# A change to a kernel

A Trainium2 kernel in raw Bass. Each change is traced through the code before it is run; then its result is given, and at the end why.

## The inputs

From the reference program:

~~~python
D_MODEL = 1024
BATCH = 1
SEQ = 1024
DEPTH = 2
GRID_W = 64
CTX_LEN = 256
RMS_EPS = 1e-6
DN_HEADS = 4
DN_DK = 128
DN_DV = 128
DN_CHUNK = 64
QKV_CONV = 3
SC_WIDTH = 512
SC_CONV = 3
DN_QK_W = DN_HEADS * DN_DK
DN_V_W = DN_HEADS * DN_DV
QKV_W = 2 * DN_QK_W + DN_V_W
C_GATE = QKV_W
C_ALPHA = C_GATE + DN_V_W
C_BETA = C_ALPHA + 2 * DN_HEADS
C_SC = C_BETA + 2 * DN_HEADS
IN0_COLS = C_SC + 3 * SC_WIDTH
MIX0_WIDTH = DN_V_W + SC_WIDTH
ATT_HEADS = 16
ATT_KV_HEADS = 4
GQA_GROUP = ATT_HEADS // ATT_KV_HEADS
ATT_HD = 64
WINDOW = 128
Q_BLOCK = 128
ROPE_BASE = 10000.0
IN1_COLS = (ATT_HEADS + 2 * ATT_KV_HEADS) * ATT_HD
MIX1_WIDTH = ATT_HEADS * ATT_HD
N_GROUPS = 4
EXPERTS_PER_GROUP = 8
N_EXPERTS = N_GROUPS * EXPERTS_PER_GROUP
TOP_K = 2
D_EXPERT = 512
MOE_BLOCK = 128
N_EVEN = (DEPTH + 1) // 2
N_ODD = DEPTH // 2
kernel_name = 'hybrid_deltanet_shortconv_swa_hmoe_prefix_dit'
F32 = jnp.float32
_drawn_inputs = setup_inputs
def setup_inputs(seed: int = 0) -> dict:
    key = jax.random.key(seed)
    ks = jax.random.split(key, 24)
    D = D_MODEL
    def nrm(k, shape, fan):
        return jax.random.normal(k, shape, F32) * (fan ** -0.5)
    def std(k, shape):
        return jax.random.normal(k, shape, F32)
    dt = jnp.exp(jax.random.uniform(ks[13], (N_EVEN, 2, DN_HEADS), F32,
                                    minval=math.log(1e-3), maxval=math.log(1e-1)))
    return {
        'x': std(ks[0], (BATCH, SEQ, D)),
        'c': std(ks[1], (BATCH, D)),
        'ctx': std(ks[2], (BATCH, CTX_LEN, D)),
        'c_ctx': std(ks[3], (D,)),
        'ada_w': nrm(ks[4], (DEPTH, D, 6 * D), D),
        'ada_b': 0.02 * std(ks[5], (DEPTH, 6 * D)),
        'norm_mix': 1.0 + 0.1 * std(ks[6], (DEPTH, D)),
        'norm_ffn': 1.0 + 0.1 * std(ks[7], (DEPTH, D)),
        'norm_final': 1.0 + 0.1 * std(ks[8], (D,)),
        'ab_w_in': nrm(ks[9], (N_EVEN, D, IN0_COLS), D),
        'ab_conv_qkv': nrm(ks[10], (N_EVEN, QKV_CONV, QKV_W), QKV_CONV),
        'ab_conv_sc': nrm(ks[11], (N_EVEN, SC_CONV, SC_WIDTH), SC_CONV),
        'ab_a_log': jnp.log(jax.random.uniform(ks[12], (N_EVEN, 2, DN_HEADS), F32, minval=1.0, maxval=16.0)),
        'ab_dt_bias': dt + jnp.log(-jnp.expm1(-dt)),
        'ab_out_norm': 1.0 + 0.1 * std(ks[14], (N_EVEN, DN_DV)),
        'ab_w_out': nrm(ks[15], (N_EVEN, MIX0_WIDTH, D), MIX0_WIDTH),
        'at_w_in': nrm(ks[16], (N_ODD, D, IN1_COLS), D),
        'at_sink': 0.5 * std(ks[17], (N_ODD, ATT_HEADS)),
        'at_w_out': nrm(ks[18], (N_ODD, MIX1_WIDTH, D), MIX1_WIDTH),
        'moe_w_group': nrm(ks[19], (DEPTH, D, N_GROUPS), D),
        'moe_w_expert': nrm(ks[20], (DEPTH, D, N_EXPERTS), D),
        'moe_w1': nrm(ks[21], (DEPTH, N_EXPERTS, D, D_EXPERT), D),
        'moe_w3': nrm(ks[22], (DEPTH, N_EXPERTS, D, D_EXPERT), D),
        'moe_w2': nrm(ks[23], (DEPTH, N_EXPERTS, D_EXPERT, D), D_EXPERT),
    }
def setup_inputs(seed=0):
    import zlib
    import numpy as np
    out = dict(_drawn_inputs(seed))
    spreads = {}
    factors = {'at_sink': 8.0}
    for name, (base, spread) in spreads.items():
        noise = np.random.default_rng([zlib.crc32(name.encode()), seed]).standard_normal(out[name].shape)
        drawn = base * np.exp(spread * noise) if base else spread * noise
        out[name] = jnp.asarray(drawn.astype(out[name].dtype))
    for name, factor in factors.items():
        out[name] = (out[name] * factor).astype(out[name].dtype)
    return out
~~~

## The kernel

This version passes the check below. Parts that the changes do not touch are left out, as marked.

~~~python
from contextlib import ExitStack, contextmanager
import numpy as np
import concourse.bass as bass
import concourse.mybir as mybir
F32 = mybir.dt.float32
I32 = mybir.dt.int32
U32 = mybir.dt.uint32
ACT = mybir.ActivationFunctionType
ALU = mybir.AluOpType
AX = mybir.AxisListType
P = 128
D = 1024
KC = D // P
SEQ, CTX = 1024, 256
TOK = SEQ + CTX
NT = TOK // P
CT = CTX // P
LT = SEQ // P
EPS = 1e-6
NH = 4
W0 = NH * P
ATT_H, ATT_KV, HD = 16, 4, 64
ATT_COLS = (ATT_H + 2 * ATT_KV) * HD
WIN = 128
GROUPS, PER = 4, 8
NE = GROUPS * PER
# ... lines 27 to 35 left out
def primed(n):
    return n + PRIME
PADTOK = TOK + 4
LAT0 = CTX + 2
SPANS = ((0, CTX), (CTX, 512), (CTX + 512, 512))
class Steps:
    def __init__(self, eng, sem, per=0):
        self.eng, self.sem, self.per, self.base, self.n = eng, sem, per, 0, 0
    def at(self, i):
        self.base, self.n = i * self.per, 0
    def link(self, ins):
        self.n += 1
        ins.then_inc(self.sem, 1)
        self.eng.wait_ge(self.sem, primed(self.base + self.n))
    def end(self):
        assert self.n == self.per, f"{self.n} links in a pass, not {self.per}"
class Kernel:
    def __init__(self, nc, dram):
        self.nc, self.dram, self.ids = nc, dram, 0
        self.scopes, self.sems, self.unprimed = [], [], []
    @contextmanager
    def scope(self):
        with ExitStack() as stack:
            self.scopes.append(stack)
            self.sems.append([])
            yield stack
            self.scopes.pop()
        if sems := self.sems.pop():
            self.nc.clear_and_free_semaphores(sems)
    def sb(self, name, shape, dt=F32):
        self.ids += 1
        return self.scopes[-1].enter_context(self.nc.sbuf_tensor(f"{name}_{self.ids}", list(shape), dt))
    def sem(self, name, start=PRIME):
        self.ids += 1
        sem = self.nc.alloc_semaphore(f"{name}_{self.ids}")
        self.sems[-1].append(sem)
        if start:
            self.unprimed.append(sem)
        return sem
    def block(self):
        for sem in self.unprimed:
            self.nc.gpsimd.sem_inc(sem, PRIME)
# ... lines 78 to 83 stand in the diff
    nc, dr = k.nc, k.dram
    Q, NW = 4, 512
    GR = MODS * D // (Q * NW)
    RQ = range(Q)
    c = k.sb("c", [P, 2, KC])
    sc = k.sb("silu_c", [P, KC, 2])
    w = k.sb("ada_w", [P, KC, Q * NW])
    rows, bias, norms = k.sb("rows", [P, GR, NW]), k.sb("bias", [P, GR, NW]), k.sb("norms", [P, NW])
    c_in, c_silu, consts_in = k.sem("c_in", 0), k.sem("c_silu", 0), k.sem("consts_in", 0)
    w_in = [k.sem(f"ada_w_in{j}", 0) for j in range(KC)]
    piece_used = k.sem("piece_used", 0)
    run_taken, scaled, rows_out, h_in = k.sem("run_taken", 0), k.sem("scaled", 0), k.sem("rows_out", 0), k.sem("h_in", 0)
    scales = [((1 + 3 * n) * D // NW + half, n, half) for n in range(2) for half in range(2)]
    scales = {(run // Q, run % Q): (n, half) for run, n, half in scales}
# ... lines 98 to 100 left out
    def _(sp):
        sp.dma_start(c[:, 0, :], dr["c_ctx"].rearrange("(p j) -> p j", p=P)).then_inc(c_in, 16)
        sp.dma_start(c[:, 1, :], dr["c"].rearrange("a (p j) -> (a p) j", p=P)).then_inc(c_in, 16)
        src = dr["ada_w"].rearrange("l (p j) (g n) -> l g p j n", p=P, g=GR)
        for g in range(GR):
            for j in range(KC):
                if g:
                    sp.wait_ge(piece_used, (g - 1) * KC + j + 1)
                sp.dma_start(w[:, j, :], src[l, g, :, j, :]).then_inc(w_in[j], 16)
    if l == 0:
        @block.gpsimd
        def _(pool):
            pool.dma_start(k.eye[:], dr["const_eye"]).then_inc(h_in, 16)
            pool.dma_start(k.tri[:], dr["const_tri"].rearrange("d p n -> p d n")).then_inc(h_in, 16)
            pool.dma_start(k.H[:, 0:CT, :], dr["ctx"].rearrange("b (t p) d -> p (b t) d", p=P)).then_inc(h_in, 16)
            pool.dma_start(k.H[:, CT:NT, :], dr["x"].rearrange("b (t p) d -> p (b t) d", p=P)).then_inc(h_in, 16)
# ... lines 117 to 120 left out
    def _(pe):
        pe.wait_ge(c_silu, 1)
        for g in range(GR):
# ... lines 124 to 127 left out
            for j in range(KC):
                pe.wait_ge(w_in[j], (g + 1) * 16)
                for q in RQ:
                    mm = pe.matmul(bank(g, q)[32 * q:32 * q + 2, :], sc[:, j, :],
                                   w[:, j, q * NW:(q + 1) * NW], start=(j == 0), stop=(j == KC - 1))
                mm.then_inc(piece_used, 1)
    @block.scalar
    def _(act):
# ... lines 136 to 138 left out
        for v in range(2):
            for q in RQ:
                act.dma_start(bias[32 * q + v:32 * q + v + 1], b[q]).then_inc(consts_in, 16)
            for (g, q), (n, half) in scales.items():
                act.dma_start(norms[32 * q + v:32 * q + v + 1, :],
                              dr[("norm_mix", "norm_ffn")[n]][l:l + 1, half * NW:(half + 1) * NW]).then_inc(consts_in, 16)
# ... lines 145 to 151 left out
    def _(dve):
        dve.wait_ge(consts_in, 16 * 16)
        for g in range(GR):
            dve.wait_ge(piece_used, (g + 1) * KC)
            for q in RQ:
                on = slice(32 * q, 32 * q + 2)
                nc.vector.tensor_tensor(rows[on, g, :], bank(g, q)[on, :], bias[on, g, :], ALU.add).then_inc(run_taken, 1)
            for q in RQ:
                if (g, q) in scales:
                    on = slice(32 * q, 32 * q + 2)
                    dve.wait_ge(run_taken, Q * g + q + 1)
                    nc.vector.scalar_tensor_tensor(out=rows[on, g, :], in0=rows[on, g, :], scalar=1.0,
                                                   in1=norms[on, :], op0=ALU.add, op1=ALU.mult).then_inc(scaled, 1)
# ... lines 165 to 171 stand in the diff
    S = k.sb("shift_rows", [P, 2, D])
    sq = k.sb("squares", [P, 3, D])
    rstd = k.sb("rstd", [P, NT])
    a = [k.sb(f"a{u}", [P, D]) for u in range(2)]
    rows_in, sumsq_ready, a_ready = k.sem("rows_in"), k.sem("sumsq_ready"), k.sem("a_ready")
    a_turned, aT_ready = k.sem("a_turned"), k.sem("aT_ready")
    a_stored = [k.sem(f"a_stored{u}") for u in range(2)]
    order, mean_ready, root_ready = k.sem("dve_order"), k.sem("mean_ready"), k.sem("root_ready")
    dve_sums, rstd_ready = k.sem("dve_sums"), k.sem("rstd_ready")
    moe = logits is not None
    NL = GROUPS + NE
    if moe:
        wr = k.sb("w_route", [P, KC, NL])
        fT = k.sb("fT", [P, 2, KC, P])
        logits_ready, logits_taken = k.sem("logits_ready"), k.sem("logits_taken")
    block = k.block()
    def passes(eng, body):
        if first == 0:
            body(0, 0, 0)
        with eng.Fori(1, NT // 2) as i:
            body(i, i if first == 0 else i - 1, 1)
    @block.sync
    def _(sp):
# ... lines 195 to 200 stand in the diff
            sp.dma_start(wr[:, :, GROUPS:],
                         dr["moe_w_expert"][l].rearrange("(j p) n -> p j n", p=P)).then_inc(rows_in, 16)
            def body(i, n, v):
                for u in range(2):
# ... lines 205 to 207 left out
            for u in range(2):
                sp.wait_ge(a_stored[u], primed(8 * (NT - first)))
    @block.scalar
    def _(act):
        for n, t in enumerate(t for t in range(first, NT) if t % 3 != 2):
# ... lines 213 to 216 left out
        nc.scalar.activation(rstd[:, first:], rstd[:, first:], ACT.Sqrt).then_inc(root_ready, 1)
        def body(i, n, v):
            for u in range(2):
# ... lines 220 to 222 left out
                for half in range(2):
                    src = k.bank[2 * u + half][:].rearrange("p (c q) -> p c q", c=4)
                    if moe:
                        dst = fT[:, u, 4 * half:4 * half + 4, :]
                    else:
                        dst = aT[:, 4 * half:4 * half + 4, ds(i * (2 * P) + u * P, P)]
                    nc.scalar.copy(dst, src).then_inc(aT_ready, 1)
        passes(act, body)
    @block.vector
    def _(dve):
        mine = [t for t in range(first, NT) if t % 3 == 2]
        for n, t in enumerate(mine):
# ... lines 235 to 239 left out
        dve.wait_ge(sumsq_ready, primed(NT - first - len(mine)))
        nc.vector.tensor_scalar(rstd[:, first:], rstd[:, first:], 1.0 / D, EPS, ALU.mult, ALU.add).then_inc(mean_ready, 1)
        dve.wait_ge(root_ready, primed(1))
        nc.vector.reciprocal(rstd[:, first:], rstd[:, first:]).then_inc(rstd_ready, 1)
        dve.wait_ge(rstd_ready, primed(1))
        dve.wait_ge(rows_in, primed(16 * (2 * len(vs) + 2 * moe)))
        st = Steps(dve, order, 2)
        def body(i, n, v):
# ... lines 248 to 258 left out
            if moe:
                for u in range(2):
                    dve.wait_ge(logits_ready, primed(2 + 2 * n + u + 1))
                    nc.vector.tensor_copy(logits[:, ds(i * 2 + u - first, 1), :].rearrange("p a e -> p (a e)"),
# ... lines 263 to 265 left out
    def _(pe):
# ... lines 267 to 269 left out
        def body(i, n, v):
            pe.wait_ge(aT_ready, primed(4 * n))
            for u in range(2):
                pe.wait_ge(a_ready, primed(2 * n + u + 1))
                for c in range(KC):
# ... lines 275 to 277 left out
            if moe:
                pe.wait_ge(logits_taken, primed(2 * n))
                for u in range(2):
                    pe.wait_ge(aT_ready, primed(4 * n + 2 * u + 2))
                    for c in range(KC):
                        mm = pe.matmul(k.bank[4 + u][:, 0:NL], fT[:, u, c, :], wr[:, c, :],
                                       start=(c == 0), stop=(c == KC - 1))
                    mm.then_inc(logits_ready, 1)
        passes(pe, body)
def project0(k, aT):
    nc, dr = k.nc, k.dram
    PARTS = 7
# ... lines 290 to 292 left out
    w = [k.sb(f"w{j}", [P, KC, P]) for j in range(PARTS)]
    wab = k.sb("w_ab", [P, KC, 4 * NH])
# ... lines 295 to 300 left out
    ones, zero = k.sb("ones", [P, P]), k.sb("zero", [P, D])
    zero_set, cleared = k.sem("zero_set"), k.sem("cleared", 0)
    r = k.sb("inv_norm", [P, 2, 512])
    w_in = [k.sem(f"w_in{j}") for j in range(PARTS)]
# ... lines 305 to 307 left out
    z_ready = [k.sem(f"z_ready{s}") for s in range(2)]
    z_copied = [k.sem(f"z_copied{s}") for s in range(2)]
# ... lines 310 to 313 left out
    y_ready, y_stored = k.sem("y_ready"), k.sem("y_stored", 0)
    bt_free = k.sem("bt_free")
    turn_taken, bt_stored = k.sem("turn_taken"), k.sem("bt_stored", 0)
    order, root_ready = k.sem("dve_order"), k.sem("root_ready")
# ... lines 318 to 324 left out
    def _(sp):
        sp.dma_start(wab[:], dr["ab_w_in"][0, :, ALPHA:SC].rearrange("(j p) n -> p j n", p=P)).then_inc(wab_in, 16)
        src = dr["ab_w_in"][0].rearrange("(j p) n -> p j n", p=P)
        for j in range(PARTS):
            sp.dma_start(w[j][:], src[:, :, COLS[j]:COLS[j] + P]).then_inc(w_in[j], 16)
# ... lines 330 to 335 left out
        with sp.Fori(1, NH) as h:
            for j in range(PARTS):
                sp.wait_ge(z_ready[j % 2], primed((h - 1) * CNT[j % 2] + use(j) + 1))
                sp.dma_start(w[j][:], src[:, :, ds(h * P + COLS[j], P)]).then_inc(w_in[j], 16)
    def store_channels(eng, part, h):
        out = dr["heads"][part]
        eng.dma_start(out[0:CT, :, ds(h * P, P)].rearrange("t p n -> p t n"),
                      z[:, 0:CTX].rearrange("p (t n) -> p t n", n=P)).then_inc(y_stored, 16)
        eng.dma_start(out[CT:NT, :, ds(h * P, P)].rearrange("t p n -> p t n"),
                      z[:, LAT0:LAT0 + SEQ].rearrange("p (t n) -> p t n", n=P)).then_inc(y_stored, 16)
    @block.gpsimd
    def _(pool):
# ... lines 348 to 351 left out
        pool.dma_start(more, zero[:].unsqueeze(1).to_broadcast([P, MAXP - 2 * NT, D])).then_inc(cleared, 16)
        with pool.Fori(0, NH) as h:
            for n, part in enumerate((0, 1)):
                pool.wait_ge(y_ready, primed(h * 2 + n + 1))
                store_channels(pool, part, h)
            for n, part in enumerate((2, 3)):
# ... lines 358 to 366 left out
    def _(pe):
        pe.wait_ge(wab_in, primed(16))
        pe.wait_ge(ones_set, primed(1))
        for t in range(NT):
            for j in range(KC):
# ... lines 372 to 375 left out
        def part(h, j):
            s = j % 2
            pe.wait_ge(w_in[j], primed((h + 1) * 16))
            pe.wait_ge(z_copied[s], primed(h * COPIED[s] + use(j)))
# ... lines 380 to 384 left out
            mm.then_inc(z_ready[s], 1)
# ... lines 386 to 395 left out
        def turns(h, n):
            if n == 0:
                pe.wait_ge(y_ready, primed(h * 2 + 2))
# ... lines 399 to 420 left out
    def _(act):
# ... lines 422 to 424 left out
        def raw(h, j, dst):
            s = j % 2
            act.wait_ge(z_ready[s], primed(h * CNT[s] + use(j) + 1))
# ... lines 428 to 430 left out
            c.then_inc(z_copied[s], 1)
# ... lines 432 to 434 left out
        def square(h, n):
            act.wait_ge(silu_ready, primed(h * 3 + n + 1))
            nc.scalar.activation(y[:, 0:PADTOK - 2], z[:, 0:PADTOK - 2], ACT.Square).then_inc(sq_ready, 1)
            for s, (_, width) in enumerate(SPANS):
                m = 3 * n + s
                act.wait_ge(norm_taken, primed(h * 6 + m + 1))
                nc.scalar.activation(r[:, m % 2, 0:width], r[:, m % 2, 0:width], ACT.Sqrt).then_inc(root_ready, 1)
# ... lines 442 to 448 left out
        with act.Fori(0, NH) as h:
# ... lines 450 to 459 left out
            act.wait_ge(z_ready[1], primed(h * CNT[1] + use(3) + 1))
# ... lines 461 to 463 left out
            c.then_inc(z_copied[1], 1)
# ... lines 465 to 470 left out
    def _(dve):
        for at in (0, CTX + 1, PADTOK - 1):
# ... lines 473 to 475 left out
        st = Steps(dve, order, 4 * 2 + 2 * 5)
# ... lines 477 to 484 left out
        def normalise(h, n, scale):
# ... lines 486 to 497 left out
            c.then_inc(y_ready, 1)
        with dve.Fori(0, NH) as h:
            st.at(h)
            dve.wait_ge(z_copied[0], primed(h * 3 + 1))
            conv(h, cq, 0)
            normalise(h, 0, P ** -0.5)
            dve.wait_ge(z_copied[1], primed(h * 2 + 1))
            conv(h, cq, NH)
            normalise(h, 1, 1.0)
            dve.wait_ge(z_copied[0], primed(h * 3 + 2))
            conv(h, cq, 2 * NH)
            dve.wait_ge(z_copied[0], primed(h * 3 + 3))
            dve.wait_ge(z_ready[1], primed(h * CNT[1] + 3))
# ... lines 511 to 519 left out
            dve.wait_ge(z_ready[0], primed(h * CNT[0] + 4))
# ... lines 521 to 526 left out
def delta_scan(k, oT):
    nc, dr = k.nc, k.dram
# ... lines 529 to 542 left out
    VB, R, VN, VD, S = per_dir("V_beta"), per_dir("R"), per_dir("v_new"), per_dir("v_decayed"), per_dir("S")
# ... lines 544 to 554 left out
    order, pool_order = k.sem("dve_order"), k.sem("pool_order")
# ... lines 556 to 569 left out
    def half(x, n, second):
# ... lines 571 to 586 left out
    def _(pool):
        nc.gpsimd.memset(ones[:], 1.0).then_inc(ones_set, 1)
        nc.gpsimd.memset(oT[:], 0.0).then_inc(state_set, 1)
# ... lines 590 to 647 left out
    def _(dve):
        dve.wait_ge(consts_in, primed(48))
        prep = Steps(dve, prep_order)
# ... lines 651 to 653 left out
        prep.link(nc.vector.scalar_tensor_tensor(out=la[:], in0=la[:], scalar=0.0, in1=tmp[:], op0=ALU.max, op1=ALU.add))
        dve.wait_ge(prep_act, primed(5))
        prep.link(nc.vector.scalar_tensor_tensor(out=la[:], in0=la[:], scalar=-1.0,
                                                 in1=alog[:].unsqueeze(1).to_broadcast(ST), op0=ALU.mult, op1=ALU.mult))
# ... lines 658 to 669 left out
        st = Steps(dve, order, 2 * (1 + 1 + 1 + 1))
        def body(s, tiles):
# ... lines 672 to 688 left out
            for n in range(MERGES):
# ... lines 690 to 693 left out
                for d in R2:
# ... lines 695 to 700 left out
                    if n < MERGES - 1:
                        t = half(T[d][:], n, d)
                        nc.vector.tensor_tensor(t, t, half(bank[d][2], n, d), ALU.subtract)
                    t = half(TT[d][:], n, 1 - d)
                    nc.vector.tensor_tensor(t, t, half(bank[d][3], n, 1 - d), ALU.subtract).then_inc(tt_ready[d], 1)
# ... lines 706 to 713 left out
            for d in R2:
                o = oT[:, :, ds(tiles[d] * P, P)]
# ... lines 716 to 724 left out
    def _(pe):
# ... lines 726 to 733 left out
        def heads(to, lhs, rhs, start=True, stop=True):
            for h in range(NH):
                mm = pe.matmul(to[:, h, :], lhs[:, h, :], rhs[:, h, :], start=start, stop=stop)
            return mm
        def body(s, tiles):
# ... lines 739 to 784 left out
                    pe.matmul(bank[d][2][:, h, :], S[d][:, h, :], QTd[d][:, h, :], start=True, stop=False)
                    mm = pe.matmul(bank[d][2][:, h, :], VN[d][:, h, :], KQ[d][:, h, :], start=False, stop=True)
                mm.then_inc(o_ready[d], 1)
            for d in R2:
# ... lines 789 to 809 stand in the diff
            for n, (at, width) in enumerate(SPANS):
                act.wait_ge(sum_ready, primed(h * 3))
                nc.scalar.activation(sq[:, n, 0:width], span(oT, h, at, width), ACT.Square).then_inc(sq_ready, 1)
            for n, (at, width) in enumerate(SPANS):
                act.wait_ge(mean_ready, primed(h * 3 + n + 1))
                nc.scalar.activation(r[:, n, 0:width], r[:, n, 0:width], ACT.Sqrt).then_inc(root_ready, 1)
    @block.tensor
    def _(pe):
        pe.wait_ge(ones_set, primed(1))
        with pe.Fori(0, NH) as h:
            for n, (at, width) in enumerate(SPANS):
                pe.wait_ge(sq_ready, primed(h * 3 + n + 1))
                pe.wait_ge(mean_ready, primed(h * 3))
                pe.matmul(k.bank[n][:, 0:width], ones[:], sq[:, n, 0:width], start=True, stop=True).then_inc(sum_ready, 1)
# ... lines 824 to 862 stand in the diff
            for half in range(2):
                for c in range(KC):
                    mm = pe.matmul(k.bank[2 * (n % 2) + half][:], lhs(c, t), w[:, c, half * 512:(half + 1) * 512],
                                   start=(c == 0), stop=(c == KC - 1))
                mm.then_inc(y_ready, 1)
    @block.vector
    def _(dve):
        dve.wait_ge(g_in, primed(32))
        for n, t in enumerate(tiles):
            if n >= 2:
                dve.wait_ge(h_added, primed(n - 1))
            for half in range(2):
                dve.wait_ge(y_ready, primed(2 * n + half + 1))
                nc.vector.tensor_tensor(y[:, n % 2, half * 512:(half + 1) * 512], k.bank[2 * (n % 2) + half][:],
                                        g[:, 0 if t < CT else 1, half * 512:(half + 1) * 512],
                                        ALU.mult).then_inc(y_scaled, 1)
    @block.gpsimd
    def _(pool):
        for n, t in enumerate(tiles):
            pool.wait_ge(y_scaled, primed(2 * n + 2))
            nc.gpsimd.tensor_tensor(k.H[:, t, :], k.H[:, t, :], y[:, n % 2, :], ALU.add).then_inc(h_added, 1)
class Table:
# ... lines 885 to 891 left out
def route(k, first, logits, slots, wts, table):
    nc, dr = k.nc, k.dram
    T = NT - first
# ... lines 895 to 919 left out
    c_in, order, exps, counted, tokens = k.sem("c_in"), k.sem("order"), k.sem("exps"), k.sem("counted"), k.sem("tokens")
# ... lines 921 to 927 left out
    def _(pool):
        nc.gpsimd.memset(ones[:], 1.0).then_inc(consts, 1)
        nc.gpsimd.tensor_tensor(strict[:], k.tri[:, 0, :], k.eye[:], ALU.subtract).then_inc(consts, 1)
        nc.gpsimd.iota(tok[:], [[P, T]], base=first * P, channel_multiplier=1).then_inc(tokens, 1)
        nc.gpsimd.memset(zero[:], first * P).then_inc(tokens, 1)
# ... lines 933 to 955 left out
    def _(dve):
        V = nc.vector
        st = Steps(dve, order)
        G, E = logits[:, :, 0:GROUPS], logits[:, :, GROUPS:].rearrange("p t (g e) -> p t g e", g=GROUPS)
# ... lines 960 to 1018 left out
        R = slice(0, NE)
# ... lines 1020 to 1050 left out
        st.link(V.scalar_tensor_tensor(out=owner[:], in0=rounds[:, 0], scalar=-float(RING), in1=owner[:], op0=ALU.mult, op1=ALU.add))
# ... lines 1052 to 1074 left out
def experts(k, l, first, table):
    nc, dr = k.nc, k.dram
# ... lines 1077 to 1100 left out
    def _(sp):
        def entry(base, m, lo, hi):
            return sp.value_load(table[0:1, ds(m + base, 1)], min_val=lo, max_val=hi)
        def load13(m, r, wait=True):
            e = entry(Table.EXPERT, m, 0, NE - 1)
            used = entry(Table.BLOCKS_UPTO, m - RING, 1, MAXP) if wait else None
            for half, name in enumerate(("moe_w1", "moe_w3")):
                if wait:
                    sp.wait_ge((xw1_ready, up_ready)[half], primed(used))
                sp.dma_start(w13[:, r, half, :], dr[name][l, ds(e, 1)].rearrange("a (p j) n -> p (a j n)", p=P)).then_inc(w13_in[r], 16)
        active = sp.value_load(table[0:1, Table.ACTIVE:Table.ACTIVE + 1], min_val=1, max_val=NE)
        sp.wait_ge(idx_in, 16)
        load13(0, 0, wait=False)
# ... lines 1114 to 1141 left out
    def _(pe):
# ... lines 1143 to 1163 left out
        def up(j, buf, loads):
# ... lines 1165 to 1168 left out
            def products(r):
                for half in R2:
# ... lines 1171 to 1176 left out
                    mm.then_inc((xw1_ready, up_ready)[half], 1)
            by_buffer(buf[1], products)
        def down(j):
# ... lines 1180 to 1185 left out
            def products(r):
                for half in R2:
# ... lines 1188 to 1194 left out
                    mm.then_inc((y0_mm, y_mm)[half], 1)
# ... lines 1196 to 1208 left out
    def copy_xT(half):
        return xT[:, 4 * half:4 * half + 4, :], k.bank[X[half]][:].rearrange("p (c q) -> p c q", c=4)
    @block.scalar
    def _(act):
        def first(j):
# ... lines 1214 to 1250 left out
        first(0)
        def body(j):
            first(j)
# ... lines 1254 to 1260 left out
    def _(dve):
# ... lines 1262 to 1266 left out
        def first(j):
# ... lines 1268 to 1280 left out
        first(0)
        def body(j):
            copy_hT(j - 1)
            first(j)
# ... lines 1285 to 1288 left out
def combine(k, l, first, slots, wts, final=False):
    nc, dr, H = k.nc, k.dram, k.H
    R2 = range(2)
    T = NT - first
    g = k.sb("gate_rows", [P, 2, D])
    y = k.sb("y", [P, T, 2, D])
    g_in, order = k.sem("g_in"), k.sem("order")
    y_in = [k.sem(f"y_in{n}", 0) for n in range(T)]
    scaled, gated, added = k.sem("scaled"), k.sem("gated"), [k.sem(f"added{u}") for u in R2]
    if final:
        w, sq, r = k.sb("norm_rows", [P, D]), k.sb("squares", [P, 2, D]), k.sb("rstd", [P, T])
        w_in, sum_ready, mean_ready, root_ready = k.sem("w_in"), k.sem("sum_ready"), k.sem("mean_ready"), k.sem("root_ready")
        normed, out_stored = k.sem("normed"), k.sem("out_stored")
    block = k.block()
    @block.sync
    def _(sp):
        for v in R2:
            spread_row(k, sp, g[:, v, :], l, v, 5, g_in)
        if final:
            sp.dma_start(w[:], dr["norm_final"].rearrange("(a n) -> a n", a=1).to_broadcast([P, D])).then_inc(w_in, 16)
            out = dr["out"].rearrange("a t d -> (a t) d")
            for n in range(T):
                sp.wait_ge(normed, primed(n + 1))
# ... lines 1312 to 1314 left out
    def _(pool):
# ... lines 1316 to 1319 left out
        for n in range(1, T, 2):
            pool.wait_ge(gated, primed(n + 1))
            nc.gpsimd.tensor_tensor(H[:, first + n, :], H[:, first + n, :], y[:, n, 1, :], ALU.add).then_inc(added[1], 1)
    @block.scalar
    def _(act):
# ... lines 1325 to 1330 left out
        if final:
            for n in range(T):
                act.wait_ge(added[n % 2], primed(n // 2 + 1))
                nc.scalar.activation(sq[:, n % 2, :], H[:, first + n, :], ACT.Square,
# ... lines 1335 to 1339 left out
    def _(dve):
        dve.wait_ge(g_in, primed(32))
        st = Steps(dve, order)
        def mean(n):
            dve.wait_ge(sum_ready, primed(n + 1))
            nc.vector.tensor_scalar(r[:, n:n + 1], r[:, n:n + 1], 1.0 / D, EPS, ALU.mult, ALU.add).then_inc(mean_ready, 1)
        for n in range(T):
# ... lines 1347 to 1349 left out
            nc.vector.tensor_tensor(y[:, n, 1, :], y[:, n, 1, :], g[:, 0 if first + n < CT else 1, :],
                                    ALU.mult).then_inc(gated, 1)
            if n % 2 == 0:
                dve.wait_ge(gated, primed(n + 1))
                nc.vector.tensor_tensor(H[:, first + n, :], H[:, first + n, :], y[:, n, 1, :], ALU.add).then_inc(added[0], 1)
        if final:
            dve.wait_ge(w_in, primed(16))
            mean(0)
            for n in range(T):
# ... lines 1359 to 1362 left out
                nc.vector.scalar_tensor_tensor(out=y[:, n, 0, :], in0=H[:, first + n, :], scalar=r[:, n:n + 1],
                                               in1=w[:], op0=ALU.mult, op1=ALU.mult).then_inc(normed, 1)
def moe(k, l, first):
    with k.scope():
        T = NT - first
        slots, wts = k.sb("slots", [P, 2, T], I32), k.sb("weights", [P, 2, T])
        table = k.sb("table", [P, Table.SIZE], I32)
        with k.scope():
            logits = k.sb("logits", [P, T, GROUPS + NE])
            with k.scope():
                norm_mod(k, l, 1, first, logits=logits)
            with k.scope():
                route(k, first, logits, slots, wts, table)
        with k.scope():
# ... lines 1377 to 1396 stand in the diff
    block = k.block()
    def rounds(t):
        return t if t < CT else CT + 3 * (t - CT)
    def stores(t):
        return sum(48 if x >= CT else 32 for x in range(t % 2, t, 2))
    def place(t):
# ... lines 1403 to 1411 stand in the diff
        for at in (0, LT + 1):
            sp.dma_start(dr["att_k"][at], pad[:]).then_inc(padded, 16)
            sp.dma_start(dr["att_v"][at], pad[:, 0:KW]).then_inc(padded, 16)
        for t in range(NT):
            s = t % 2
            sp.wait_ge(taken, primed(rounds(t + 1)))
            if t >= CT:
                sp.dma_start(dr["att_q"][t - CT], out[s][:, 0:8, :].rearrange("p c n -> p (c n)")).then_inc(stored[s], 16)
            sp.dma_start(dr["att_k"][place(t)], out[s][:, 8:12, :].rearrange("p c n -> p (c n)")).then_inc(stored[s], 16)
            sp.dma_start(dr["att_v"][place(t)], z[s][:, QW + KW:]).then_inc(stored[s], 16)
        for s in R2:
            sp.wait_ge(stored[s], primed(stores(NT + s)))
# ... lines 1424 to 1430 stand in the diff
                pe.wait_ge(z_copied, primed(t - 1))
            for g in ((2,) if t < CT else (0, 1, 2)):
                for c in range(KC):
                    mm = pe.matmul(k.bank[3 * s + g][:], aT[:, c, t * P:(t + 1) * P], w[:, c, g * 512:(g + 1) * 512],
                                   start=(c == 0), stop=(c == KC - 1))
            mm.then_inc(z_ready, 1)
        def turn(t):
            s = t % 2
            pe.wait_ge(kd_ready, primed(t + 1))
            for g in ((2,) if t < CT else (0, 1, 2)):
                r = rounds(t) + (g if t >= CT else 0)
                if r >= 2:
                    pe.wait_ge(taken, primed(r - 1))
                for q in range(4):
                    c = 4 * g + q
                    src = (kd[s][:].rearrange("p h a d -> p (h a d)")[:, (c - 8) * P:(c - 7) * P] if g == 2 else
                           rt[s][:].rearrange("p h a b f -> p (h a b f)")[:, c * P:(c + 1) * P])
                    mm = pe.transpose(k.bank[6 + r % 2][:, q * P:(q + 1) * P], src, k.eye[:])
# ... lines 1449 to 1455 left out
    def _(act):
        for t in range(NT + 1):
            if t < NT:
                s = t % 2
                act.wait_ge(z_ready, primed(t + 1))
                if t >= 2:
                    act.wait_ge(stored[s], primed(stores(t)))
                for g in ((2,) if t < CT else (0, 1, 2)):
                    c = nc.scalar.copy(z[s][:, g * 512:(g + 1) * 512], k.bank[3 * s + g][:])
                c.then_inc(z_copied, 1)
                if t < CT:
                    act.wait_ge(z_copied, primed(t + 1))
                    keys = z[s][:, QW:QW + KW].rearrange("p (h d) -> p h d", h=ATT_KV)
                else:
                    act.wait_ge(first_ready, primed(t - CT + 1))
                    act.wait_ge(second_ready, primed(t - CT + 1))
# ... lines 1472 to 1475 left out
            if t > 0:
                u = t - 1
                for g in ((2,) if u < CT else (0, 1, 2)):
                    r = rounds(u) + (g if u >= CT else 0)
# ... lines 1480 to 1482 left out
    def halves(t):
        s = t % 2
        u = z[s][:, 0:QW + KW].rearrange("p (h a b f) -> p h a b f", a=2, b=2, f=NF)
        cos, sin = (rope[:, t - CT, n].unsqueeze(1).to_broadcast([P, RH, 2, NF]) for n in R2)
        return u[:, :, :, 0, :], u[:, :, :, 1, :], cos, sin
    @block.vector
    def _(dve):
        dve.wait_ge(rope_in, primed(16))
        st = Steps(dve, dve_order)
        for t in range(CT, NT):
            dve.wait_ge(z_copied, primed(t + 1))
# ... lines 1494 to 1499 left out
    def _(pool):
        nc.gpsimd.memset(pad[:], 0.0).then_inc(pad_set, 1)
        pool.wait_ge(rope_in, primed(16))
        st = Steps(pool, pool_order)
        for t in range(CT, NT):
            pool.wait_ge(z_copied, primed(t + 1))
            pool.wait_ge(turned, primed(rounds(t - 1)))
            a, b, cos, sin = halves(t)
# ... lines 1508 to 1514 stand in the diff
    PAIRS, KVS = ATT_H // 2, ATT_KV
    M, KM = 2 * PAIRS, 2 * KVS
    PASSES = LT // 2
    SCALE = HD ** -0.5
    q, kw = [k.sb(f"q{u}", [P, PAIRS, P]) for u in R2], [k.sb(f"k_win{u}", [P, 3, KVS, P]) for u in R2]
    vw, band = [k.sb(f"v_win{u}", [P, 3, KVS * HD]) for u in R2], [k.sb(f"band{u}", [P, W]) for u in R2]
    kc, vc = k.sb("k_ctx", [P, KVS, C]), k.sb("v_ctx", [P, CT, KVS * HD])
# ... lines 1522 to 1528 left out
    s_ready, max_ready, p_ready, order = k.sem("s_ready"), k.sem("max_ready"), k.sem("p_ready"), k.sem("dve_order")
# ... lines 1530 to 1549 left out
    def _(sp):
        for t in range(CT):
            sp.dma_start(kc[:, :, t * P:(t + 1) * P], dr["att_k"][LT + 2 + t].rearrange("p (h n) -> p h n", h=KVS)).then_inc(ctx_in, 16)
        sp.dma_start(vc[:], dr["att_v"][LT + 2:].rearrange("t p n -> p t n")).then_inc(ctx_in, 16)
        sp.dma_start(sink[:], dr["at_sink"].to_broadcast([P, ATT_H])).then_inc(ctx_in, 16)
        def load(b, u):
            sp.dma_start(q[u][:].rearrange("p c n -> p (c n)"), dr["att_q"][ds(b, 1)].rearrange("a p n -> p (a n)")).then_inc(blk_in[u], 16)
            sp.dma_start(kw[u][:].rearrange("p t h n -> p t (h n)"), dr["att_k"][ds(b, 3)].rearrange("t p n -> p t n")).then_inc(blk_in[u], 16)
            sp.dma_start(vw[u][:], dr["att_v"][ds(b, 3)].rearrange("t p n -> p t n")).then_inc(blk_in[u], 16)
# ... lines 1559 to 1564 stand in the diff
                load(i * 2 + u, u)
    @block.tensor
    def _(pe):
        pe.wait_ge(ctx_in, primed(64))
        def scores(n, m):
# ... lines 1570 to 1574 left out
            for h in R2:
                on = slice(HD * h, HD * h + HD)
# ... lines 1577 to 1605 left out
        with pe.Fori(0, PASSES) as n:
# ... lines 1607 to 1615 left out
    def _(act):
# ... lines 1617 to 1630 left out
        with act.Fori(0, PASSES) as n:
# ... lines 1632 to 1643 left out
    def _(pool):
        with pool.Fori(0, PASSES) as n:
# ... lines 1646 to 1650 left out
    def _(dve):
# ... lines 1652 to 1655 left out
        st = Steps(dve, order, M * 4)
        def maxima(n, m):
# ... lines 1658 to 1661 left out
            heads = slice(2 * (m % PAIRS), 2 * (m % PAIRS) + 2)
# ... lines 1663 to 1681 left out
        with dve.Fori(0, PASSES) as n:
# ... lines 1683 to 1685 left out
            for m in range(M):
# ... lines 1687 to 1696 left out
                if m % 2:
                    dve.wait_ge(o_ready, primed(n * KM + g + 1))
                    V.tensor_copy(att[:, 2 * kv:2 * kv + 2, ds(n * (2 * P) + u * P, P)],
                                  k.bank[6 + fill(m, 3) % 2][:, 0:2 * P].rearrange("p (c n) -> p c n", c=2)).then_inc(o_taken, 1)
            st.end()
def constants():
# ... lines 1703 to 1705 left out
    for n in range(LEVELS):
        pair = (i[:, None] >> (n + 1)) == (i[None, :] >> (n + 1))
        for d, low in enumerate((i[:, None] > i[None, :], i[:, None] < i[None, :])):
# ... lines 1709 to 1725 left out
def build(nc, dram):
    k = Kernel(nc, dram)
    with k.scope():
        k.bank = [k.scopes[-1].enter_context(nc.psum_tensor(f"bank{b}", [P, 512], F32)) for b in range(8)]
        k.H = k.sb("H", [P, NT, D])
        k.eye = k.sb("eye", [P, P])
        k.tri = k.sb("tri", [P, 2, P])
        with k.scope():
            modulation(k, 0)
        with k.scope():
            k.gate = k.sb("gate", [P, NH, TOK])
            k.short = k.sb("short", [P, NH, TOK])
            k.ab = k.sb("ab", [P, NT, 4 * NH])
            with k.scope():
                aT = k.sb("aT", [P, KC, TOK])
                with k.scope():
                    norm_mod(k, 0, 0, 0, aT=aT)
                with k.scope():
                    project0(k, aT)
            with k.scope():
                oT = k.sb("oT", [P, NH, TOK])
# ... lines 1747 to 1769 stand in the diff
          "at_sink", "at_w_out", "moe_w_group", "moe_w_expert", "moe_w1", "moe_w3", "moe_w2")
def kernel(**inputs):
    import concourse.bacc as bacc
    from concourse.bass_utils import run_bass_kernel_spmd
    nc = bacc.Bacc("TRN2", target_bir_lowering=False, num_devices=1)
    arrays, dram = {}, {}
    for name, a in [(n, np.ascontiguousarray(inputs[n])) for n in INPUTS] + list(constants().items()):
        arrays[f"in_{name}"] = a
        dram[name] = nc.dram_tensor(f"in_{name}", a.shape, mybir.dt.from_np(a.dtype), kind="ExternalInput").ap()
    for name, shape, dt in (
        ("mods", (2, 2, MODS * D), F32),
        ("heads", (4, NT, P, W0), F32),
        ("moe_x", (TOK, D), F32),
# ... lines 1783 to 1785 left out
        ("moe_y", (SLOTS, D), F32),
        ("slot_token", (SLOTS + P, 1), I32),
    ):
        dram[name] = nc.dram_tensor(name, shape, dt).ap()
    dram["out"] = nc.dram_tensor("out", (1, SEQ, D), F32, kind="ExternalOutput").ap()
    build(nc, dram)
    r = run_bass_kernel_spmd(nc, [arrays], core_ids=[0])
    return r.results[0]["out"]
~~~

## The check

Each version is built for the chip and then run in the instruction-level simulator with its race detector on. The run must end, and the outputs must be finite and agree with the reference within bounds. A version can fail by a data race, a semaphore race, a deadlock, NaN or inf, wrong values, a read of memory that it has not written, or a refusal by the build. The simulator fills memory that was never written with NaN and refuses most reads of bytes that still belong to an earlier tile. The race detector takes semaphore waits and drains, with what follows from them, as order. Queue order serves between TensorE's matmuls and transposes, except in the row-tile case below; on another engine it does not order a compute instruction's write after an earlier compute instruction's read, whatever the distance. It also counts as data races, when nothing orders them, two engines on one PSUM bank and 32-partition quadrant, reads included; two matmuls from different row tiles of one tiling mode into one bank and quadrant; and two Pool instructions in which different Q7 cores both read or both write the same 16 partitions, the cores being counted from each operand's start partition. A wait on an engine's compute instruction covers its earlier compute instructions. Most reads of SBUF or PSUM bytes last written under another tensor's name are refused, padding included.

## Change 1, to the kernel above

~~~diff
--- before.py
+++ after.py
@@ -78,6 +78,16 @@
         self.unprimed = []
         self.nc.all_engine_barrier()
         return self.scopes[-1].enter_context(self.nc.Block())
+class Early:
+    def __init__(self, k, name, order):
+        self.src, self.order = k.dram[name][0].rearrange("(j p) n -> p j n", p=P), order
+        self.w = k.sb(name, [P, KC, 512 * len(order)])
+        self.w_in = k.sem(f"{name}_in")
+        self.all_in = 16 * len(order)
+    def load(self, sp):
+        for g in self.order:
+            at = slice(g * 512, (g + 1) * 512)
+            sp.dma_start(self.w[:, :, at], self.src[:, :, at]).then_inc(self.w_in, 16)
 def ds(i, n):
     return bass.ds(i, n)
 def modulation(k, l, block=None, banks_free=None):
@@ -165,7 +175,7 @@
 def spread_row(k, eng, dst, l, v, m, done):
     row = k.dram["mods"][l, v:v + 1, m * D:(m + 1) * D]
     eng.dma_start(dst, row.to_broadcast([P, D])).then_inc(done, 16)
-def norm_mod(k, l, which, first, aT=None, logits=None):
+def norm_mod(k, l, which, first, aT=None, logits=None, early=None):
     nc, dr, H = k.nc, k.dram, k.H
     vs = (0, 1) if first == 0 else (1,)
     A = k.sb("scale_rows", [P, 2, D])
@@ -195,6 +205,8 @@
         for v in vs:
             spread_row(k, sp, A[:, v, :], l, v, 1 + 3 * which, rows_in)
             spread_row(k, sp, S[:, v, :], l, v, 3 * which, rows_in)
+        if early:
+            early.load(sp)
         if moe:
             sp.dma_start(wr[:, :, 0:GROUPS],
                          dr["moe_w_group"][l].rearrange("(j p) n -> p j n", p=P)).then_inc(rows_in, 16)
@@ -789,21 +801,28 @@
                 pe.wait_ge(vd_ready[d], primed(s + 1))
                 heads(bank[d][3], K[d], VD[d]).then_inc(ds_ready[d], 1)
         passes(pe, body)
-def gate_heads(k, oT):
+def gate_heads(k, oT, early):
     nc, dr = k.nc, k.dram
     ones, wn = k.sb("ones", [P, P]), k.sb("out_norm", [P, 1])
     sq, r = k.sb("squares", [P, 3, 512]), k.sb("rstd", [P, 3, 512])
     w_in, ones_set, sq_ready, sum_ready = k.sem("w_in"), k.sem("ones_set"), k.sem("sq_ready"), k.sem("sum_ready")
     mean_ready, root_ready, gated, order = k.sem("mean_ready"), k.sem("root_ready"), k.sem("gated"), k.sem("dve_order")
+    normed = k.sem("normed")
     block = k.block()
     def span(x, h, at, width):
         return x[:, ds(h, 1), at:at + width].rearrange("p a n -> p (a n)")
     @block.sync
     def _(sp):
         sp.dma_start(wn[:], dr["ab_out_norm"].rearrange("a p -> p a")).then_inc(w_in, 16)
+        early.load(sp)
     @block.gpsimd
     def _(pool):
         nc.gpsimd.memset(ones[:], 1.0).then_inc(ones_set, 1)
+        with pool.Fori(0, NH) as h:
+            for n, (at, width) in enumerate(SPANS):
+                pool.wait_ge(normed, primed(h * 3 + n + 1))
+                o = span(oT, h, at, width)
+                nc.gpsimd.tensor_tensor(o, o, span(k.gate, h, at, width), ALU.mult).then_inc(gated, 1)
     @block.scalar
     def _(act):
         with act.Fori(0, NH) as h:
@@ -824,39 +843,35 @@
     @block.vector
     def _(dve):
         dve.wait_ge(w_in, primed(16))
-        st = Steps(dve, order, 6)
+        st = Steps(dve, order, 3)
         with dve.Fori(0, NH) as h:
             st.at(h)
             for n, (at, width) in enumerate(SPANS):
                 dve.wait_ge(sum_ready, primed(h * 3 + n + 1))
-                dve.wait_ge(gated, primed(h * 3))
+                dve.wait_ge(normed, primed(h * 3))
                 nc.vector.tensor_scalar(r[:, n, 0:width], k.bank[n][:, 0:width], 1.0 / P, EPS, ALU.mult,
                                         ALU.add).then_inc(mean_ready, 1)
             for n, (at, width) in enumerate(SPANS):
                 dve.wait_ge(root_ready, primed(h * 3 + n + 1))
                 st.link(nc.vector.reciprocal(r[:, n, 0:width], r[:, n, 0:width]))
                 o = span(oT, h, at, width)
-                st.link(nc.vector.scalar_tensor_tensor(out=o, in0=o, scalar=wn[:], in1=r[:, n, 0:width],
-                                                       op0=ALU.mult, op1=ALU.mult))
-                nc.vector.tensor_tensor(o, o, span(k.gate, h, at, width), ALU.mult).then_inc(gated, 1)
+                nc.vector.scalar_tensor_tensor(out=o, in0=o, scalar=wn[:], in1=r[:, n, 0:width],
+                                               op0=ALU.mult, op1=ALU.mult).then_inc(normed, 1)
             st.end()
-def project_out(k, l, first, lhs, w_name):
+def project_out(k, l, first, lhs, weights):
     nc, dr = k.nc, k.dram
-    w, g = k.sb("w_out", [P, KC, D]), k.sb("gate_rows", [P, 2, D])
+    w, w_in, g = weights.w, weights.w_in, k.sb("gate_rows", [P, 2, D])
     y = k.sb("y", [P, 2, D])
-    w_in, g_in, y_ready, y_scaled, h_added = k.sem("w_in"), k.sem("g_in"), k.sem("y_ready"), k.sem("y_scaled"), k.sem("h_added")
+    g_in, y_ready, y_scaled, h_added = k.sem("g_in"), k.sem("y_ready"), k.sem("y_scaled"), k.sem("h_added")
     block = k.block()
     tiles = range(first, NT)
     @block.sync
     def _(sp):
-        for half in range(2):
-            sp.dma_start(w[:, :, half * 512:(half + 1) * 512],
-                         dr[w_name][0, :, half * 512:(half + 1) * 512].rearrange("(j p) n -> p j n", p=P)).then_inc(w_in, 16)
         for v in range(2):
             spread_row(k, sp, g[:, v, :], l, v, 2, g_in)
     @block.tensor
     def _(pe):
-        pe.wait_ge(w_in, primed(32))
+        pe.wait_ge(w_in, primed(weights.all_in))
         for n, t in enumerate(tiles):
             if n >= 2:
                 pe.wait_ge(y_scaled, primed(2 * n - 2))
@@ -1377,20 +1392,20 @@
             experts(k, l, first, table)
         with k.scope():
             combine(k, l, first, slots, wts, final=(l == 1))
-def project1(k, aT):
+def project1(k, aT, weights):
     nc, dr = k.nc, k.dram
     R2 = range(2)
     QW, KW = ATT_H * HD, ATT_KV * HD
     RH = (QW + KW) // HD
     NF = HD // 4
-    w = k.sb("w_in", [P, KC, ATT_COLS])
+    w, w_in = weights.w, weights.w_in
     rope = k.sb("rope", [P, LT, 2, 2, NF])
     z, rt = [k.sb(f"z{s}", [P, ATT_COLS]) for s in R2], [k.sb(f"rotated{s}", [P, RH, 2, 2, NF]) for s in R2]
     kd = [k.sb(f"k_twice{s}", [P, ATT_KV, 2, HD]) for s in R2]
     out = [k.sb(f"turned{s}", [P, 12, P]) for s in R2]
     t1, t2, t3, t4 = (k.sb(f"t{n}", [P, RH, 2, NF]) for n in range(4))
     pad = k.sb("zero", [P, ATT_KV * P])
-    w_in, rope_in, z_ready, z_copied = k.sem("w_in"), k.sem("rope_in"), k.sem("z_ready"), k.sem("z_copied")
+    rope_in, z_ready, z_copied = k.sem("rope_in"), k.sem("z_ready"), k.sem("z_copied")
     first_ready, second_ready, kd_ready = k.sem("first_ready"), k.sem("second_ready"), k.sem("kd_ready")
     turned, taken, dve_order, pool_order = k.sem("turned"), k.sem("taken"), k.sem("dve_order"), k.sem("pool_order")
     stored, pad_set, padded = [k.sem(f"stored{s}") for s in R2], k.sem("pad_set"), k.sem("padded")
@@ -1403,9 +1418,6 @@
         return t - CT + 1 if t >= CT else LT + 2 + t
     @block.sync
     def _(sp):
-        for g in (2, 0, 1):
-            sp.dma_start(w[:, :, g * 512:(g + 1) * 512],
-                         dr["at_w_in"][0, :, g * 512:(g + 1) * 512].rearrange("(j p) n -> p j n", p=P)).then_inc(w_in, 16)
         sp.dma_start(rope[:].rearrange("p t a b f -> p t (a b f)"),
                      dr["const_rope"].rearrange("(t p) a b f -> p t (a b f)", p=P)).then_inc(rope_in, 16)
         sp.wait_ge(pad_set, primed(1))
@@ -1424,7 +1436,7 @@
         sp.wait_ge(padded, primed(64))
     @block.tensor
     def _(pe):
-        pe.wait_ge(w_in, primed(48))
+        pe.wait_ge(w_in, primed(weights.all_in))
         def project(t):
             s = t % 2
             if t >= 2:
@@ -1508,7 +1520,7 @@
             nc.gpsimd.tensor_tensor(t3[:], a, sin, ALU.mult)
             st.link(nc.gpsimd.tensor_tensor(t4[:], b, cos, ALU.mult))
             nc.gpsimd.tensor_tensor(rt[t % 2][:, :, :, 1, :], t3[:], t4[:], ALU.add).then_inc(second_ready, 1)
-def attend(k, att):
+def attend(k, att, early):
     nc, dr = k.nc, k.dram
     R2 = range(2)
     W, C = 3 * P, CTX
@@ -1559,6 +1571,7 @@
             sp.dma_start(band[u][:], dr["const_band"][ds(b, 1)].rearrange("a p n -> p (a n)")).then_inc(blk_in[u], 16)
         for u in R2:
             load(u, u)
+        early.load(sp)
         with sp.Fori(1, PASSES) as i:
             for u in R2:
                 sp.wait_ge(o_ready, primed((i - 1) * KM + (u + 1) * KVS))
@@ -1747,23 +1760,26 @@
                 with k.scope():
                     delta_scan(k, oT)
                 with k.scope():
-                    gate_heads(k, oT)
-                with k.scope():
-                    project_out(k, 0, 0, lambda c, t: (oT if c < NH else k.short)[:, c % NH, t * P:(t + 1) * P],
-                                "ab_w_out")
+                    w_out = Early(k, "ab_w_out", (0, 1))
+                    with k.scope():
+                        gate_heads(k, oT, w_out)
+                    with k.scope():
+                        project_out(k, 0, 0, lambda c, t: (oT if c < NH else k.short)[:, c % NH, t * P:(t + 1) * P], w_out)
         moe(k, 0, 0)
         with k.scope():
             aT = k.sb("aT", [P, KC, TOK])
+            w_in = Early(k, "at_w_in", (2, 0, 1))
             with k.scope():
-                norm_mod(k, 1, 0, 0, aT=aT)
+                norm_mod(k, 1, 0, 0, aT=aT, early=w_in)
             with k.scope():
-                project1(k, aT)
+                project1(k, aT, w_in)
         with k.scope():
             att = k.sb("att", [P, KC, SEQ])
+            w_out = Early(k, "at_w_out", (0, 1))
             with k.scope():
-                attend(k, att)
+                attend(k, att, w_out)
             with k.scope():
-                project_out(k, 1, CT, lambda c, t: att[:, c, (t - CT) * P:(t - CT + 1) * P], "at_w_out")
+                project_out(k, 1, CT, lambda c, t: att[:, c, (t - CT) * P:(t - CT + 1) * P], w_out)
         moe(k, 1, CT)
 INPUTS = ("x", "c", "ctx", "c_ctx", "ada_w", "ada_b", "norm_mix", "norm_ffn", "norm_final", "ab_w_in",
           "ab_conv_qkv", "ab_conv_sc", "ab_a_log", "ab_dt_bias", "ab_out_norm", "ab_w_out", "at_w_in",
~~~

### Trace

1. Hunks in order.
 - `Early`: a holder for a weight tensor `w` [P, 8, 512·n], one semaphore `w_in`, `all_in` = 16·n, and `load`, which issues n DMAs.
 - `norm_mod`: new argument `early`; `early.load(sp)` after the row loads.
 - `gate_heads`: `early.load(sp)` on SP; new semaphore `normed`; the gate multiply moves from VectorE to a Pool loop; the wait on `gated` becomes one on `normed`; `Steps` 6 → 3.
 - `project_out`: `w`, `w_in` come from `weights`; its own loads are removed; the PE wait becomes `weights.all_in`.
 - `project1`: the same with 48 KiB of weights.
 - `attend`: `early.load(sp)` after the first two block loads.
 - `build`: three `Early` objects in scopes that enclose both the loader and the user.

2. `Early` shapes. `k.dram[name][0].rearrange("(j p) n -> p j n", p=P)` on [1, 1024, 1024] gives [128, 8, 1024]; on at_w_in [1, 1024, 1536] it gives [128, 8, 1536]. Order (0, 1) fills columns 0:512 and 512:1024; order (2, 0, 1) fills 1024:1536, 0:512 and 512:1024. Every column of `w` is written. Row 128j+p goes to partition p, index j, as the removed loads did. Each run is 512 fp32 elements, and each destination step stays within one partition. The operand is legal.

3. Who primes `w_in`, and when? `k.sem` appends to `self.sems[-1]` and `self.unprimed`. `Early(...)` is built before the inner `with k.scope()`, so the semaphore belongs to the outer scope. The next `k.block()` is that of `gate_heads`, `norm_mod` or `attend`; it runs `sem_inc(sem, PRIME)`, empties the list, then calls `all_engine_barrier`. The DMAs follow that barrier. The user's later `k.block()` finds the list without it, so it is not primed twice. Final values are PRIME+32, PRIME+48 and PRIME+32.

4. Could the semaphore be cleared under a DMA in flight? Leaving the inner scope pops and clears only the inner list. `w_in` is cleared when the outer scope ends, after PE has passed `pe.wait_ge(w_in, primed(weights.all_in))` for the full count. The Trainium skill's DMA page says that only the full increment means all data has landed. With two DMAs the wait asks for 32, the whole sum, and with three for 48, so no partial mixture of completions can meet it. Closed.

5. Bytes of `w` across blocks. `self.scopes[-1]` at construction is the outer stack, so freeing the inner tensors does not free `w`; the user's tensors are placed beside it. PE reads under the same tensor name that the DMA wrote. Do older accesses to those bytes race with the load? Each load follows the `all_engine_barrier` of its block. For attend, `project1`'s SP ends by waiting on `stored[s]` and `padded`, so its stores are done. For norm_mod of layer 1, the bytes were `combine`'s `y`, where the passing version's DMA into `scale_rows` also landed right after the same block boundary; `y_in` is a load, consumed before the ops on `y`. The scan's unseen lines hold any DMAs of its own; what is printed shows only waited loads (`consts_in`).

6. Space. Resident: H 40 KiB, eye 0.5, tri 1, together 41.5 KiB. Layer 1 norm: + aT 40 + w 48 + A 8 + S 8 + squares 12 + two a's 8 + rstd, about 165.5 KiB; below about 208 KiB. Gate phase: 41.5 + gate 20 + short 20 + ab 0.6 + oT 20 + w 32 + sq 6 + r 6 + ones 0.5, about 147 KiB. `project_out` and `project1` hold the same tensors as before. `attend`: 41.5 + att 32 + w 32 + the printed q 8, k_win 12, v_win 6, band 3, k_ctx 4, v_ctx 2 gives 140.5 KiB; lines 1522 to 1528 add more and the total cannot be formed. About 67 KiB is left for them, and a score row of 640 fp32 is 2.5 KiB.

7. `gate_heads`, `Steps(dve, order, 3)`. In each pass only the three reciprocals use `st.link`; `st.end()` asserts 3 == 3. Head 0 waits for PRIME+1, +2, +3; head 1, base 3, for PRIME+4 to +6; head 3 for PRIME+10 to +12. Increments total 12. Each reciprocal is complete before the `scalar_tensor_tensor` that reads `r[:, n]`.

8. `normed`. DVE increments it three times per head. Pool waits `primed(h * 3 + n + 1)`: head 0 at 1, 2, 3; head 2 at 7, 8, 9; head 3 at 10, 11, 12. The multiply then reads and writes the span just normalised. Does DVE touch that span again? Its next reads and writes of oT are other SPANS or the next head, disjoint columns. ScalarE squares for head h read oT[h]; DVE overwrites oT[h] only after `root_ready` ≥ h·3+n+1, and the Sqrt that raises it follows all three squares on ScalarE, so that wait covers them. Pool comes after DVE through `normed`. Pool reads `k.gate`, which earlier blocks wrote; no engine writes it here.

9. The replaced wait. Before head 1, `dve.wait_ge(normed, primed(3))` precedes `tensor_scalar` writing `r[:, n]`. The readers of `r` in head 0 are the three `scalar_tensor_tensor`, all counted by `normed`. Pool does not read `r`. So the old `gated` wait guarded nothing that is now unguarded. No deadlock: `normed` depends on `root_ready`, `mean_ready` and `sum_ready`, none of which depends on Pool after its memset of `ones`, which is first in its queue.

10. Pool legality. Both inputs and the output are fp32 in SBUF and Pool touches no PSUM. All operands start at partition 0, so each Q7 core handles the same 16 partitions in successive instructions, and successive spans are disjoint. The skill's warning about one Pool instruction reading what another core wrote therefore does not arise. In place, element on element, overlap is exact.

11. Pool's last multiplies: `gated` has no waiter now, and PE reads oT in the next block. The boundary is the block's end plus `all_engine_barrier` in `project_out`. Is that enough for Pool? The final `h_added` increments of `project_out` also have no waiter in their block (the last wait is `primed(n - 1)`), and the next block reads `k.H`; the passing kernel thus relies on the same boundary for a Pool tensor_tensor. The clear of `gated` rests on the same boundary.

12. Removed blocks. `project_out`'s SP still loads the gate rows for `g_in` = 32, which DVE awaits. `project1`'s SP still loads rope and stores the outputs. `at_w_out` is loaded before SP's Fori in `attend`; its DMAs do not wait on anything, so the loop's loads are only delayed. In `norm_mod`, `early.load` raises `w_in`, not `rows_in`, so DVE's `16 * (2 * len(vs) + 2 * moe)` still holds; moe calls pass no `early`.

13. Values: normalise, scale, then gate, the same products in fp32. Forecast: a pass. The riskiest new access is Pool's in-place multiply on oT, closed by `pool.wait_ge(normed, primed(h * 3 + n + 1))` and, for PE, by the barrier of the next block. What remains is the unseen space in `attend` and Pool's tail at the boundary.

Verdict before the run: it passes the check (chance of passing: 88 in 100).

### Result

The version passed the check.

## Why change 1 passed

A near version failed with a data race:

~~~text
RaceCondition: Single-core race (core 0)
WRITE(rstd_232) without proper synchronization with prior op READ(rstd_232) which is DVE instruction #788, but this WRITE is only synchronized with DVE instructions through #787.
[cut]
~~~

From that version to this one:

~~~diff
--- before.py
+++ after.py
@@ -849,4 +849,5 @@
             for n, (at, width) in enumerate(SPANS):
                 dve.wait_ge(sum_ready, primed(h * 3 + n + 1))
+                dve.wait_ge(normed, primed(h * 3))
                 nc.vector.tensor_scalar(r[:, n, 0:width], k.bank[n][:, 0:width], 1.0 / P, EPS, ALU.mult,
                                         ALU.add).then_inc(mean_ready, 1)
~~~

The easiest place to break was the reuse of `r` across heads. The change takes `st.link` off the `scalar_tensor_tensor` that reads `r[:, n, 0:width]`. Within a head, the linked reciprocal of the next span covers the reads of spans 0 and 1, because a wait on an engine's compute instruction covers its earlier compute instructions. Nothing links the read of span 2. In the next head `tensor_scalar` writes `r[:, 2, ...]` on the same engine, and `sum_ready` does not help: PE raises it after `sq_ready` and `mean_ready`, neither of which follows that read.

The line that keeps it right is `dve.wait_ge(normed, primed(h * 3))`, which at head 1 asks for all three `scalar_tensor_tensor` of head 0. The near version differs only by lacking it. Its message says the WRITE of `rstd_232` is synchronized with DVE only through #787, while DVE #788 reads it: likely #788 is the span-2 `scalar_tensor_tensor`, #787 the reciprocal just before it, and the write the next head's `tensor_scalar`.

The deciding rule is the check's: queue order on an engine other than TensorE does not order a compute instruction's write after an earlier compute instruction's read. The Pool multiply is ordered behind its writer by `pool.wait_ge(normed, primed(h * 3 + n + 1))`.

On a chip. No chip run of this version is shown, and a pass in the simulator leaves that open.

The trace in hindsight. The forecast was right. Step 9 decided it: it names the wait on `normed` and the `scalar_tensor_tensor` reads that it counts.

One statement there is false: "The readers of `r` in head 0 are the three `scalar_tensor_tensor`". There are nine reads: three Sqrt, three reciprocals, three `scalar_tensor_tensor`. The conclusion stands, as each Sqrt is awaited through `root_ready` and each reciprocal through `order`. The step also does not narrow the need to span 2.

Step 13 ranked Pool's multiply as riskiest; the near run failed on `rstd_232` instead.

The pass settles, for the simulator, step 6's unseen space in `attend` and step 11's block boundary. Step 5's placement of `w` over `combine`'s `y` was a guess, and its scan part rested on left-out lines. Step 11 is too wide in saying that the clear of `gated` rests on the same boundary: `scope` calls `clear_and_free_semaphores` when the scope of `gate_heads` ends, after the block's end but before the `all_engine_barrier` of `project_out`, so the clear rests on the block's end and cannot rest on that barrier.

To carry over. When a later instruction of a loop moves to another engine and its semaphore and links go with it, list every remaining reader of each buffer that the next trip rewrites, the same engine's last reader included, and find the wait that counts it.
